# A change to a kernel

A Trainium2 kernel in raw Bass. Each change is traced through the code before it is run; then its result is given, and at the end why.

## The inputs

From the reference program:

~~~python
D_MODEL = 1024
BATCH = 1
SEQ = 512
DEPTH = 1
N_META = 16
CHUNK = 128
PAD_FRONT = CHUNK - N_META
D_MIX = D_MODEL
RET_HEADS = 4
RET_DK = D_MIX // 2 // RET_HEADS
RET_DV = D_MIX // 2 // RET_HEADS
MLSTM_HEADS = 4
MLSTM_DH = D_MIX // 2 // MLSTM_HEADS
CONV_K = 5
N_EXPERTS = 16
EC_CAPACITY = 2
D_FF = 128 * ((8 * D_MODEL // 3 + 127) // 128)
ROPE_BASE = 10000.0
EPS = 1e-6
NEG = -1e30
RET_QK = RET_HEADS * RET_DK
RET_V = RET_HEADS * RET_DV
ML_W = MLSTM_HEADS * MLSTM_DH
N_GATES = 4 * MLSTM_HEADS
PROJ_SIZES = (RET_QK, RET_QK, RET_V, RET_V, ML_W, ML_W, ML_W, ML_W, N_GATES)
PROJ_COLS = sum(PROJ_SIZES)
SPLIT_AT = tuple(int(s) for s in np.cumsum(PROJ_SIZES)[:-1])
N_MEM = 256
SSD_D_INNER = D_MODEL
SSD_HEAD_DIM = 64
SSD_HEADS = SSD_D_INNER // SSD_HEAD_DIM
SSD_GROUPS = 4
SSD_HEADS_PER_GROUP = SSD_HEADS // SSD_GROUPS
SSD_STATE = 128
SSD_CONV = 4
SSD_CHUNK = 128
SSD_CONV_DIM = SSD_D_INNER + 2 * SSD_GROUPS * SSD_STATE
DIL_HEADS_PER_GROUP = 4
def setup_inputs(seed=0):
    out = dict(first_inputs(seed))
    for name, value in second_inputs(seed + 1).items():
        if name != "x":
            out[name + "_2"] = value
    return out
def setup_inputs(seed=0):
    import zlib
    import numpy as np
    out = dict(_drawn_inputs(seed))
    spreads = {}
    factors = {'conv_b': 3.337,
     'dil_q_norm_w_2': 6.268,
     'dil_k_norm_w_2': 6.015,
     'mem_norm_w_2': 5.351,
     'mem_q_norm_w_2': 7.268,
     'mem_k_norm_w_2': 5.875,
     'ssd_conv_b_2': 8.0,
     'ssd_d_2': 8.0,
     'ssd_norm_w_2': 5.457,
     'norm_ffn_w_2': 3.942}
    for name, (base, spread) in spreads.items():
        noise = np.random.default_rng([zlib.crc32(name.encode()), seed]).standard_normal(out[name].shape)
        drawn = base * np.exp(spread * noise) if base else spread * noise
        out[name] = jnp.asarray(drawn.astype(out[name].dtype))
    for name, factor in factors.items():
        out[name] = (out[name] * factor).astype(out[name].dtype)
    return out
~~~

## The kernel

This version passes the check below. Parts that the changes do not touch are left out, as marked.

~~~python
from contextlib import ExitStack, contextmanager
import concourse.bass as bass
from concourse import mybir
ALU = mybir.AluOpType
ACT = mybir.ActivationFunctionType
F32 = mybir.dt.float32
I32 = mybir.dt.int32
U32 = mybir.dt.uint32
F32R = mybir.dt.float32r
AX_X = mybir.AxisListType.X
P = 128
D = 1024
KD = D // P
SEQ = 512
META = 16
TOK = SEQ + META
HALF = TOK // 2
EPS = 1e-6
NEG = -1e30
NT = SEQ // P
# ... lines 21 to 28 left out
REL_BASE = 400
REL_W = REL_BASE + TOK
EXPERTS = 16
CAP = 2 * TOK // EXPERTS
# ... lines 33 to 41 left out
class Stage:
    def __init__(self, nc, name):
        self.nc, self.name, self.stack = nc, name, ExitStack()
# ... lines 45 to 49 left out
    def sb(self, name, shape, dt=F32, side="left"):
        return self.stack.enter_context(self.nc.sbuf_tensor(f"{self.name}_{name}", shape, dt, side=side,
                                                            align_bytes=MATMUL_ALIGN if dt == F32R else 32))
    def ps(self, name, shape, dt=F32):
        return self.stack.enter_context(self.nc.psum_tensor(f"{self.name}_{name}", shape, dt))
    def sem(self, name):
        return self.nc.alloc_semaphore(f"{self.name}_{name}")
# ... lines 57 to 61 left out
    before = nc.snapshot_sems()
# ... lines 63 to 66 left out
        self.eng, self.sem, self.n = eng, sem, 0
    def issue(self, ins):
        self.n += 1
        ins.then_inc(self.sem, 1)
# ... lines 71 to 75 left out
def load(nc, name, pairs):
    with Stage(nc, name) as st:
        landed = st.sem("landed")
        with nc.Block() as block:
            @block.sync
            def _(sp):
                for dst, src in pairs:
                    sp.dma_start(dst, src).then_inc(landed, 16)
                sp.wait_ge(landed, 16 * len(pairs))
def normalise(nc, name, x, tiles, gain_col, ident, xT, gain_row=None, kept=None, feed=None, prime=False, loads=(), late_loads=(),
              ahead=None, tile_product=None, gain_in=None, tile_loads=None, side_loads=()):
# ... lines 87 to 90 left out
        inv = st.sb("inv", [P, n_tiles])
        rstd = st.sb("rstd", [P, n_tiles])
        squares = st.sb("squares", [P, D]) if kept is None else None
        scaled = st.sb("scaled", [P, 2, D]) if kept is None else None
        gained = st.sb("gained", [P, 2, KD, P]) if split and kept is None else None
        turned = st.ps("turned", [P, 2, D])
        x_in = [st.sem(f"x_in{n}") for n in range(n_tiles if tile_loads else 0)]
        gain_done, high_done = st.sem("gain_done"), st.sem("high_done")
        cleared, squared, inverted, rooted = (st.sem(s) for s in ("cleared", "squared", "inverted", "rooted"))
        scale_done, turn_done, evac_done = st.sem("scale_done"), st.sem("turn_done"), st.sem("evac_done")
        dve_order, loaded, late_in, side_in = (st.sem(s) for s in ("dve_order", "loaded", "late_in", "side_in"))
# ... lines 102 to 215 left out
                def _(pool):
                    feed.pool(pool)
# ... lines 218 to 268 left out
        self.col, self.rows, self.parts, self.tokens, self.after = col, rows, parts, tokens, after
        self.store, self.follow = store, follow
def token_jobs(tiles, width, emit, eng="act"):
# ... lines 272 to 275 left out
        tiles, 256, lambda nc, i, r, ps, n=n: nc.vector.tensor_tensor(
            x[:r, i, n * 256:(n + 1) * 256], x[:r, i, n * 256:(n + 1) * 256], ps, ALU.add), "dve"))
# ... lines 278 to 290 left out
    for _, job in jobs:
# ... lines 292 to 299 left out
        high_done, low_done, product_done = st.sem("high_done"), st.sem("low_done"), st.sem("product_done")
# ... lines 301 to 312 left out
            def _(sp):
                for c, (w, _, _) in enumerate(chunks):
                    if c >= 2:
                        sp.wait_ge(low_done, c - 1)
                    sp.dma_start(slot_of(raw, c), w).then_inc(raw_in[c % 2], 16)
# ... lines 318 to 358 left out
            def _(act):
                def split(c):
                    act.wait_ge(raw_in[c % 2], 16 * (c // 2 + 1))
                    act.copy(slot_of(high, c), slot_of(raw, c)).then_inc(high_done, 1)
                split_and_take_out(act, "act", split)
            @block.vector
            def _(dve):
                def split(c):
                    dve.wait_ge(high_done, c + 1)
                    dve.tensor_tensor(slot_of(low, c), slot_of(raw, c), slot_of(high, c).bitcast(F32),
                                      ALU.subtract).then_inc(low_done, 1)
                split_and_take_out(dve, "dve", split)
SIDES = 3
class Feed:
    def __init__(self, nc, st, name, chunks, banks=3, wide=256, k_max=KD, pause=(), lead=0, side=(NT, 256),
                 dve_first=False, ring=None, primed=False, offset=0, kept=None):
        self.nc, self.chunks, self.banks, self.dve_first = nc, chunks, banks, dve_first
        self.jobs = [(c, job) for c, (_, _, js, *_) in enumerate(chunks) for job in js]
        self.first, self.last = {}, {}
        for n, (c, _) in enumerate(self.jobs):
# ... lines 379 to 382 left out
        for n, (_, job) in enumerate(self.jobs):
# ... lines 384 to 392 left out
        self.n_chunks, self.ticks = len(chunks), self.when[-1] + banks + 3
        self.begin = self.end = 0
        self.at = {"pe": 0, "act": 0, "dve": 0, "pool": 0, "sp": 0}
# ... lines 396 to 405 left out
        self.high_done, self.low_done, self.product_done = (
            st.sem(f"{name}_{s}") for s in ("high_done", "low_done", "product_done"))
# ... lines 408 to 428 left out
    def allot(self, ticks):
        assert all(a == self.end for a in self.at.values()), self.at
        self.begin, self.end = self.end, min(self.end + ticks, self.ticks)
# ... lines 432 to 435 left out
    def deal(self, front, steps, tail):
        rest = self.end - self.begin - sum(front) - sum(tail)
        return front + tuple(rest * (k + 1) // steps - rest * k // steps for k in range(steps)) + tail
# ... lines 439 to 443 left out
        now = range(self.at[engine], stop)
        self.at[engine] = max(self.at[engine], stop)
# ... lines 446 to 451 left out
        kp, nk, cols = self.chunks[c][0].shape
# ... lines 453 to 466 left out
    def sp(self, sp, r=0, rounds=1):
# ... lines 468 to 562 left out
    def dve(self, dve, r=0, rounds=1):
        for t in self.share("dve", r, rounds):
            self.take_out(dve, "dve", self.job_at.get(t - self.lag))
            self.follow(dve, "dve", t)
# ... lines 567 to 583 left out
    def run(self, ticks=None, extra=None, last=None, first=None):
# ... lines 585 to 587 left out
            def _(sp):
                if extra is not None:
                    extra(sp)
                self.sp(sp)
                if last is not None:
                    last(sp)
            @block.scalar
            def _(act):
                self.act(act)
            @block.vector
            def _(dve):
                if first is not None:
                    first(dve)
                self.dve(dve)
            @block.gpsimd
            def _(pool):
                self.pool(pool)
            @block.tensor
            def _(pe):
                self.pe(pe)
    def load(self, name, pairs, ticks, before=None):
        landed = self.nc.alloc_semaphore(name + "_landed")
# ... lines 610 to 617 left out
def split_of(st, name, shape, side="left"):
# ... lines 619 to 621 left out
        high_done, low_done = st.sem("high_done"), st.sem("low_done")
        with nc.Block() as block:
            @block.scalar
            def _(act):
                for src, (high, _) in pairs:
                    act.copy(high, src).then_inc(high_done, 1)
            @block.vector
            def _(dve):
                for n, (src, (high, low)) in enumerate(pairs):
                    dve.wait_ge(high_done, n + 1)
                    dve.tensor_tensor(low, src, high.bitcast(F32), ALU.subtract).then_inc(low_done, 1)
                dve.wait_ge(low_done, len(pairs))
def head_moments(dve, order, var_ready, y, tiles, h, stats, moments, inv):
    n_t = len(tiles)
    cs, part = slice(h * n_t, (h + 1) * n_t), slice(h * P, (h + 1) * P)
    for n, (i, rows, _) in enumerate(tiles):
        order.issue(dve.bn_stats(stats[:rows, h * n_t + n, :], y[:rows, i, part]))
    order.settle()
    for n, (i, rows, _) in enumerate(tiles):
# ... lines 641 to 645 left out
    n_t, part = len(tiles), slice(h * P, (h + 1) * P)
    dve.wait_ge(root_ready, h + 1)
    for n, (i, rows, _) in enumerate(tiles):
# ... lines 649 to 652 left out
    for whole, rows in ((slice(0, NT), P), (slice(NT, NT + 1), META)):
# ... lines 654 to 657 left out
    scale = float(P) ** -0.5
# ... lines 659 to 661 left out
    deal = feed.deal((2, 1, 1), steps, (1, 2, 2, 2))
    keys_ring = 4
    with Stage(nc, "ret") as st:
        cos = st.sb("cos", [P, TOK])
        sin = st.sb("sin", [P, TOK])
# ... lines 667 to 676 left out
        inv = st.sb("inv", [P, n_t * HEADS])
        scores = st.ps("scores", [P, 2, 1024])
        mixed = st.ps("mixed", [P, 2, 512])
        landed, gn_in, trig_in, rot_half, rotated, arg_done = (
            st.sem(s) for s in ("landed", "gn_in", "trig_in", "rot_half", "rotated", "arg_done"))
        exp_done, decay_ready, scored, weighted_ready, key_mixed, mix_out = (
            st.sem(s) for s in ("exp_done", "decay_ready", "scored", "weighted_ready", "key_mixed", "mix_out"))
        var_ready, root_ready, dve_order, act_order = (
            st.sem(s) for s in ("var_ready", "root_ready", "dve_order", "act_order"))
# ... lines 686 to 702 left out
            def _(pool):
                feed.pool(pool)
# ... lines 705 to 878 left out
        run = st.sb("run", [HEADS, 2, TOK])
        rows4 = st.sb("rows4", [HEADS, 4, TOK])
        top = st.sb("top", [HEADS, 2, TOK])
        turned = st.ps("turned", [P, len(ALL_TILES), 16])
        moved, abs_done, soft_done, rows_done, turn_done, copied, stored, dve_order, act_order = (
            st.sem(s) for s in ("moved", "abs_done", "soft_done", "rows_done", "turn_done", "copied", "stored",
                                "dve_order", "act_order"))
        first = COLS_1["gate_b"][0]
# ... lines 887 to 937 left out
            def _(pool):
                feed.pool(pool)
# ... lines 940 to 965 left out
            def _(dve):
                for ap in aps:
                    dve.memset(ap, value).then_inc(done, 1)
                dve.wait_ge(done, len(aps))
def mlstm(nc, io, qk, v1, mo, y, g_col, exp_col, max_dram, feed, mo_last, ident, ymT, rqk_load):
    scale = float(P) ** -0.5
# ... lines 972 to 975 left out
    deal = feed.deal((), steps, (1, 1, 1, 1, 1, 1))
# ... lines 977 to 989 left out
        inv = st.sb("inv", [P, n_t * HEADS])
        scores = st.ps("scores", [P, 2, 1024])
        mixed = st.ps("mixed", [P, 2, 512])
        landed, scored, raw_ready, exp_ready, weight_ready, key_mixed, mix_out = (
            st.sem(s) for s in ("landed", "scored", "raw_ready", "exp_ready", "weight_ready", "key_mixed", "mix_out"))
        head_ready, turn_done, turn_high, turn_low, rqk_in = (
            st.sem(s) for s in ("head_ready", "turn_done", "turn_high", "turn_low", "rqk_in"))
        var_ready, root_ready, gn_in, dve_order = (
            st.sem(s) for s in ("var_ready", "root_ready", "gn_in", "dve_order"))
# ... lines 999 to 1041 left out
            def _(pool):
                feed.pool(pool)
# ... lines 1044 to 1239 left out
def turn_rows(nc, name, x, tiles, ident, xT, k_tiles=KD, feed=None):
    split = isinstance(xT, tuple)
    with Stage(nc, name) as st:
        turned = st.ps("turned", [P, 2, D])
        turn_done, high_done, taken = st.sem("turn_done"), st.sem("high_done"), st.sem("taken")
# ... lines 1245 to 1262 left out
            def _(act):
                for n in range(len(tiles)):
                    if split:
                        act.wait_ge(turn_done, n + 1)
                        act.copy(part(xT[0], n), turned_of(n)).then_inc(high_done, 1)
                    if feed is not None:
                        feed.act(act, n, len(tiles))
# ... lines 1270 to 1283 left out
                def _(pool):
                    feed.pool(pool)
                @block.sync
                def _(sp):
                    feed.sp(sp)
# ... lines 1289 to 1293 left out
        total = st.sb("total", [P, n_t])
# ... lines 1295 to 1300 left out
        turned = st.ps("turned", [P, 1024])
        taken = st.sem("taken")
        u_stored, h_stored, logits_done, shifted, exp_done, aff_done, turn_done, idx_done, slot_turned = (
            st.sem(s) for s in ("u_stored", "h_stored", "logits_done", "shifted", "exp_done", "aff_done",
                                "turn_done", "idx_done", "slot_turned"))
# ... lines 1306 to 1319 left out
            def _(pool):
                for q in range(FF_AHEAD):
                    for half in range(2):
                        pool.wait_ge(ring.high_done, 2 * q + half + 1)
                        ring.make_low(pool, q, half).then_inc(ring.low_done, 1)
# ... lines 1325 to 1374 left out
            def _(act):
                act.wait_ge(shifted, 1)
                act.activation(logits[:, :, :], logits[:, :, :], ACT.Exp).then_inc(exp_done, 1)
                for q in range(FF_RING):
                    act.wait_ge(ring.raw_in[q], 16)
                    for half in range(2):
                        act.copy(ring.half_of(ring.high, q, half), ring.half_of(ring.raw, q, half)
                                 ).then_inc(ring.high_done, 1)
FF_CHUNK = 512
FF_CHUNKS = [(c, min(FF_CHUNK, D_FF - c)) for c in range(0, D_FF, FF_CHUNK)]
# ... lines 1385 to 1418 left out
    def load(self, sp, e, q):
        kind, c = FF_BLOCKS[q]
        first, width = FF_CHUNKS[c]
        src = self.tensors[kind][bass.ds(e, 1)].squeeze(0)[:, KD * first:KD * (first + width)]
        sp.dma_start(self.slot_of(self.raw, q)[:, 0:KD * width], src).then_inc(self.raw_in[q % FF_RING], 16)
# ... lines 1424 to 1485 left out
            def _(sp):
                def loads(e, first):
                    for q in range(first, FF_NB):
                        sp.wait_ge(low_done, (e * FF_NB + q) * 2 + 2)
                        ring.load(sp, e, q)
                loads(0, FF_RING + FF_AHEAD)
                with sp.Fori(1, EXPERTS) as e:
                    loads(e, 0)
# ... lines 1494 to 1701 left out
            def columns(index, n):
                return w_in[:, :, index * 512 + n * 256:index * 512 + (n + 1) * 256]
# ... lines 1704 to 1736 left out
            def values(n):
                return token_jobs(ALL_TILES, 256, lambda nc, i, r, ps: nc.scalar.copy(
                    late["v1"][:r, i, 2 * n:2 * n + 2, 0:P], ps.rearrange("p (h e) -> p h e", h=2)))
# ... lines 1740 to 1839 left out
N_MEM = 256
# ... lines 1841 to 1852 left out
MEM_HD = 192
MEM_W = HEADS * MEM_HD
# ... lines 1855 to 1862 left out
PEER_HEADS = 8
PEER_KEYS = 128
PEER_TOP = 16
PEER_SLOTS = PEER_HEADS * PEER_TOP
# ... lines 1867 to 1919 left out
                def _(pe):
                    feed.pe(pe)
                @block.gpsimd
                def _(pool):
                    feed.pool(pool)
                @block.sync
                def _(sp):
                    feed.sp(sp)
# ... lines 1928 to 1972 left out
            def _(pool):
                feed.pool(pool)
            @block.tensor
            def _(pe):
                def turn(m, x, k_tiles):
                    if m >= 2:
                        pe.wait_ge(slot_free, m - 1)
                    for k in range(k_tiles):
                        last = pe.transpose(turned[:, m % 2, k * P:(k + 1) * P], x[:, k * P:(k + 1) * P], ident[:, :])
                    last.then_inc(turn_done, 1)
# ... lines 1983 to 2180 left out
            def _(act):
                order = InOrder(act, act_order)
                act.activation(a[:, :], cols[:SSD_HEADS, a_log:a_log + 1], ACT.Exp).then_inc(a_done, 1)
                act.wait_ge(abs_done, 1)
                order(act.activation(soft[:, :], soft[:, :], ACT.Exp, scale=-1.0))
                act.activation(soft[:, :], soft[:, :], ACT.Ln, bias=1.0).then_inc(soft_done, 1)
                feed.act(act)
            @block.gpsimd
            def _(pool):
                feed.pool(pool)
# ... lines 2191 to 2213 left out
            def _(sp):
                feed.sp(sp, 0, 2)
                sp.wait_ge(rows_done, 1)
                sp.dma_start(scratch, acum[:, :]).then_inc(stored, 16)
                feed.sp(sp, 1, 2)
                sp.wait_ge(stored, 16)
def ssd(nc, io, xbc, acum_dram, acum_col, x_dt, z, y, feed, z_end):
    ring = 2 * SSD_RATIO
    with Stage(nc, "ssd") as st:
# ... lines 2223 to 2227 left out
        scores = st.ps("scores", [P, 2, 512])
        mixed = st.ps("mixed", [P, 2, 512])
        landed, scored, raw_ready, arg_ready, exp_ready, weight_ready, mix_done, mix_out, dve_order = (
# ... lines 2231 to 2233 left out
        with nc.Block() as block:
# ... lines 2235 to 2252 left out
            def _(pool):
                feed.pool(pool)
# ... lines 2255 to 2271 left out
            def _(dve):
# ... lines 2273 to 2312 left out
                dve.wait_ge(mix_out, SSD_HEADS)
# ... lines 2314 to 2317 left out
            def _(pe):
                def score(g):
                    for n in range(NT):
                        m = g * NT + n
                        if m >= 2:
                            pe.wait_ge(raw_ready, m - 1)
                        pe.matmul(scores[:, m % 2, n * P:], xbc[:, KD + g, n * P:(n + 1) * P],
                                  xbc[:, KD + SSD_GROUPS + g, n * P:SEQ], start=True, stop=True
                                  ).then_inc(scored, 1)
                def mix(p):
                    pe.wait_ge(weight_ready, NT * (p + 1))
                    if p >= 2:
                        pe.wait_ge(mix_out, p - 1)
                    for i in range(NT):
                        for n in range(i + 1):
                            last = pe.matmul(mixed[:, p % 2, i * SSD_HD:(i + 1) * SSD_HD], weight[:, p % 2, n, i * P:(i + 1) * P],
                                             x_dt[:, n, p * SSD_HD:(p + 1) * SSD_HD], start=(n == 0), stop=(n == i))
                        last.then_inc(mix_done, 1)
                score(0)
                for p in range(SSD_HEADS):
                    feed.pe(pe, p, SSD_HEADS)
                    if p % SSD_RATIO == SSD_RATIO - 1 and p + 1 < SSD_HEADS:
# ... lines 2340 to 2357 stand in the diff
            def _(sp):
                sp.dma_start(pos_i[:, :], io["positions"]).then_inc(landed, 16)
                sp.dma_start(inv[:, :], io["c_inv"].partition_broadcast(P)).then_inc(landed, 16)
                feed.sp(sp)
                sp.wait_ge(landed, 32)
            @block.vector
            def _(dve):
# ... lines 2365 to 2372 stand in the diff
                    order(dve.tensor_scalar(t, t, magic, None, ALU.add))
                    order(dve.tensor_scalar(t, t, magic, None, ALU.subtract))
                    order(dve.scalar_tensor_tensor(r, t, -two_pi[0], ang[:, :, :], ALU.mult, ALU.add))
                    order(dve.scalar_tensor_tensor(r, t, -two_pi[1], r, ALU.mult, ALU.add))
                    order(dve.scalar_tensor_tensor(r, t, -two_pi[2], r, ALU.mult, ALU.add))
                    if w:
                        order(dve.tensor_scalar(r, r, 1.5707963267948966, None, ALU.add))
# ... lines 2380 to 2395 stand in the diff
                feed.act(act, 0, 4)
                act.wait_ge(reduced, 1)
                act.activation(rest[:, :, :, :], rest[:, :, :, :], ACT.Sin).then_inc(sines, 1)
                feed.act(act, 3, 4)
            @block.gpsimd
            def _(pool):
                feed.pool(pool)
            @block.tensor
            def _(pe):
                feed.pe(pe)
def attend(nc, name, units, ident, groups, wide, scale, s, pT, feed):
    n_u = len(units)
    rounds = n_u + 2
    with Stage(nc, name) as st:
        peak = st.sb("peak", [P, 2])
        total = st.sb("total", [P, 4])
        scores = st.ps("scores", [P, groups, 512])
        turned = st.ps("turned", [P, 2, 512])
        mixed = st.ps("mixed", [P, 512])
        scored, masked, peaked, exped, turn_done, turn_out, mix_done, mix_out, dve_order = (
            st.sem(x) for x in ("scored", "masked", "peaked", "exped", "turn_done", "turn_out", "mix_done",
                                "mix_out", "dve_order"))
        with nc.Block() as block:
            @block.tensor
            def _(pe):
                def score(u):
                    pieces, w, _, _, _ = units[u]
                    if u:
                        pe.wait_ge(masked, u)
# ... lines 2425 to 2427 left out
                    last.then_inc(scored, 1)
                def turn(u):
                    _, w, _, _, _ = units[u]
                    pe.wait_ge(exped, u + 1)
                    for g in range(groups):
                        m = u * groups + g
                        if m >= 2:
                            pe.wait_ge(turn_out, m - 1)
# ... lines 2436 to 2439 left out
                def mix(u):
                    _, w, _, values, out = units[u]
# ... lines 2442 to 2458 left out
            def _(dve):
                order = InOrder(dve, dve_order)
                for u in range(rounds):
                    if u < n_u:
                        _, w, mask, _, _ = units[u]
                        dve.wait_ge(scored, u + 1)
                        if u >= 2:
                            dve.wait_ge(turn_done, (u - 1) * groups)
                        now = s[u % 2][:, :, 0:w]
# ... lines 2468 to 2471 left out
                        dve.sem_inc(masked, 1)
                        order(dve.tensor_reduce(peak[:, u % 2:u % 2 + 1], now, mybir.AxisListType.XY, ALU.max))
                        dve.tensor_scalar(peak[:, u % 2:u % 2 + 1], peak[:, u % 2:u % 2 + 1], -1.0, None,
                                          ALU.mult).then_inc(peaked, 1)
                    if u >= 2:
                        v, out = u - 2, units[u - 2][4]
                        dve.wait_ge(mix_done, v + 1)
                        order(dve.reciprocal(total[:, v % 4:v % 4 + 1], total[:, v % 4:v % 4 + 1]))
                        dve.tensor_scalar(out, mixed[:, 0:out.shape[1]], total[:, v % 4:v % 4 + 1], None,
                                          ALU.mult).then_inc(mix_out, 1)
                    feed.dve(dve, u, rounds)
            @block.scalar
            def _(act):
                for u in range(rounds):
                    if 1 <= u <= n_u:
                        v, w = u - 1, units[u - 1][1]
                        if v >= 2:
                            act.wait_ge(mix_done, v - 1)
                        for g in range(groups):
                            m = v * groups + g
                            act.wait_ge(turn_done, m + 1)
                            act.copy(pT[v % 2][:, g, 0:w], turned[:, m % 2, 0:w]).then_inc(turn_out, 1)
                    if u < n_u:
                        w = units[u][1]
                        act.wait_ge(peaked, u + 1)
                        if u >= 4:
                            act.wait_ge(mix_out, u - 3)
                        now = s[u % 2][:, :, 0:w]
# ... lines 2500 to 2505 stand in the diff
            @block.sync
            def _(sp):
                feed.sp(sp)
def best16(dve, order, rows, n):
    for vals, where, x in rows:
# ... lines 2511 to 2524 left out
def query_scores(nc, io, x, hn, hnT, ident, v, ix, late, table):
    hc = 2 * PEER_HEADS
    ring = 3
    now = hc - LATE
    w_q = io["peer_w_query_2"][0].rearrange("(k p) c -> p k c", p=P)
    with Stage(nc, "query") as st:
# ... lines 2531 to 2534 left out
        scored, sc_taken = (st.sem(s) for s in ("scored", "sc_taken"))
        dve_order = InOrder(nc.vector, st.sem("best_order"))
        def job(c):
            def emit(nc, ps):
                if c >= ring:
                    nc.scalar.wait_ge(scored, c - ring + 1)
                return nc.scalar.copy(qT[:, c % ring, :], ps)
            def score(nc):
                if c >= 2:
                    nc.tensor.wait_ge(sc_taken, c - 1)
                for i in range(NT):
                    last = nc.tensor.matmul(ps_scores[:, c % 2, i * P:(i + 1) * P], qT[:, c % ring, i * P:(i + 1) * P],
                                            keys[:, c, :], start=True, stop=True)
                last.then_inc(scored, 1)
# ... lines 2549 to 2572 left out
G_TOK = 4
# ... lines 2574 to 2576 left out
G_KEYS = 8
G_LOADS = PEER_KEYS // G_KEYS
AB_RING = 4
LATE = 2
# ... lines 2581 to 3173 left out
            def _(pool):
                feed.pool(pool)
# ... lines 3176 to 3186 left out
def second_block(nc, io, x, h_dram, ident, out, dbg=None):
# ... lines 3188 to 3195 left out
    with Stage(nc, "b2") as st:
# ... lines 3197 to 3200 left out
        with Stage(nc, "branches") as br:
# ... lines 3202 to 3273 left out
            with Stage(nc, "ssdbuf") as s1:
# ... lines 3275 to 3282 left out
                def convolved(t):
                    def emit(nc, ps):
# ... lines 3285 to 3288 left out
                        for back in range(SSD_CONV):
                            j = SSD_CONV - 1 - back
                            tap = cols[:, w0 + t * SSD_CONV + j:w0 + t * SSD_CONV + j + 1]
                            if back == 0:
                                ins = nc.vector.tensor_scalar(a, ps, tap, cols[:, b0 + t:b0 + t + 1],
                                                              ALU.mult, ALU.add)
                            else:
                                nc.vector.wait_ge(conv_done, done + back - t)
                                ins = nc.vector.scalar_tensor_tensor(a[:, back:SEQ], ps[:, 0:SEQ - back], tap,
                                                                     a[:, back:SEQ], ALU.mult, ALU.add)
                            if j:
                                ins.then_inc(conv_done, 1)
# ... lines 3301 to 3317 left out
                ssd_feed = feed = Feed(nc, s1, "proj_ssd", chunks, lead=1, dve_first=True, ring=ring, kept=qkv_staging)
# ... lines 3319 to 3336 left out
                           gain_row[:, :], feed)
                feed.run()
                if dbg: dbg("y_ssd", y[:, :, :])
                y_ssd = y
            mq = br.sb("mq", [P, NT, MEM_W])
# ... lines 3342 to 3357 stand in the diff
                feed.allot(4)
                rope(nc, io, qkv[:, :, 0:2 * DIL_W].rearrange("p i (h e) -> p i h e", e=DIL_HD), feed)
                qkT = s1.sb("qkT", [P, 2 * DIL_W // P, SEQ])
                for a, part in enumerate(("turn_dil_q", "turn_dil_k")):
# ... lines 3362 to 3387 stand in the diff
                ssd_side = Stage(nc, "ssdside")
                ssdS = split_of(ssd_side, "ssdS", [P, KD, SEQ], side="right")
                mkv = s1.sb("mkv", [P, N_MEM // P, 2 * MEM_W])
                merged = s1.sb("merged", [P, KD, SEQ])
                q_gain = s1.sb("q_gain", [P, MEM_HD])
                k_gain = s1.sb("k_gain", [P, MEM_HD])
                gated, merged_high, merged_low = (s1.sem(s) for s in ("gated", "merged_high", "merged_low"))
                x_back = s1.sem("x_back")
# ... lines 3396 to 3418 left out
                units = [([[(mqT[a:a + n, t, i * P:(i + 1) * P], mkT[a:a + n, t, :]) for t, a, n in pieces_of(hd)]],
# ... lines 3420 to 3422 left out
                spare = [mkv[:, r % 2, r // 2 * N_MEM:(r // 2 + 1) * N_MEM].unsqueeze(1) for r in range(4)]
# ... lines 3424 to 3450 left out
def constants():
    import numpy as np
    f = np.float32
    half = P // 2
    inv = (f(10000.0) ** (-np.arange(half, dtype=f) / f(half))).astype(f)
# ... lines 3456 to 3464 stand in the diff
        "c_cos": np.concatenate([np.cos(ang)] * 2).astype(f),
        "c_sin": np.concatenate([-np.sin(ang), np.sin(ang)]).astype(f),
        "c_ahead": np.maximum(x, 0).astype(f),
        "c_behind": np.maximum(-x, 0).astype(f),
        "c_diag": (1.0 + (x == 0)).astype(f),
        "c_keep": np.stack([c >= p, c <= p], 1).astype(f),
# ... lines 3471 to 3484 left out
def layouts(inputs):
    import numpy as np
    cat = np.concatenate
    conv = channel_columns(inputs["conv_w"][0].T)
    gate_b = np.zeros((P, 4), np.float32)
    gate_b[:HEADS] = inputs["b_gates"][0].reshape(4, HEADS).T
    heads = np.zeros((P, 2), np.float32)
    heads[:SSD_HEADS, 0] = inputs["ssd_dt_bias_2"][0]
    heads[:SSD_HEADS, 1] = inputs["ssd_a_log_2"][0]
    return {
        "p_cols_2": np.ascontiguousarray(cat([
# ... lines 3496 to 3502 stand in the diff
        "mem_k_row": inputs["mem_k_norm_w_2"], "ffn_g_row_2": inputs["norm_ffn_w_2"],
        "mix_g_row_2": inputs["norm_mix_w_2"],
        "final_g_row": inputs["final_norm_g"].reshape(1, D),
        **{k: inputs[k] for k in ("mem_2", "w_in_2", "w_mem_kv_2", "w_ssd_br_2", "w_dil_br_2", "w_mem_br_2",
                                  "w_out_2", "peer_w_query_2", "peer_down_2")},
        **peer_tables(inputs),
# ... lines 3509 to 3530 left out
~~~

## The check

Each version is built for the chip and then run in the instruction-level simulator with its race detector on. The run must end, and the outputs must be finite and agree with the reference within bounds. A version can fail by a data race, a semaphore race, a deadlock, NaN or inf, wrong values, a read of memory that it has not written, or a refusal by the build. The simulator fills memory that was never written with NaN and refuses most reads of bytes that still belong to an earlier tile.

## Change 1, to the kernel above

~~~diff
--- before.py
+++ after.py
@@ -2340,18 +2340,18 @@
                         score(p // SSD_RATIO + 1)
                     mix(p)
 def rope(nc, io, qk, feed):
-    heads = 2 * DIL_HEADS
+    near, far = (0, DIL_J), (DIL_J, DIL_HEADS)
     two_pi = (6.28125, 0.00193500518798828125, 3.0199159819567e-07)
     magic = 1.5 * 2.0 ** 23
     pi = 3.1415925
     with Stage(nc, "rope") as st:
-        pos_i = st.sb("pos_i", [P, NT], I32)
-        pos = st.sb("pos", [P, NT])
+        pos_i = st.sb("pos_i", [P, 2 * NT], I32)
+        pos = st.sb("pos", [P, 2 * NT])
         inv = st.sb("inv", [P, ROT_HALF])
-        ang = st.sb("ang", [P, NT, ROT_HALF])
-        turns = st.sb("turns", [P, 2, NT, ROT_HALF])
-        rest = st.sb("rest", [P, 2, NT, ROT_HALF])
-        a, b, c, d = (st.sb(s, [P, heads, ROT_HALF]) for s in "abcd")
+        ang = st.sb("ang", [P, 2 * NT, ROT_HALF])
+        turns = st.sb("turns", [P, 2, 2 * NT, ROT_HALF])
+        rest = st.sb("rest", [P, 2, 2 * NT, ROT_HALF])
+        a, b, c, d = (st.sb(s, [P, NT, far[1] - far[0], ROT_HALF]) for s in "abcd")
         landed, reduced, sines, dve_order = (st.sem(s) for s in ("landed", "reduced", "sines", "dve_order"))
         with nc.Block() as block:
             @block.sync
@@ -2365,8 +2365,8 @@
                 order = InOrder(dve, dve_order)
                 dve.wait_ge(landed, 32)
                 order(dve.tensor_copy(pos[:, :], pos_i[:, :]))
-                order(dve.tensor_tensor(ang[:, :, :], pos[:, :].unsqueeze(2).broadcast_to([P, NT, ROT_HALF]),
-                                        inv[:, :].unsqueeze(1).broadcast_to([P, NT, ROT_HALF]), ALU.mult))
+                order(dve.tensor_tensor(ang[:, :, :], pos[:, :].unsqueeze(2).broadcast_to([P, 2 * NT, ROT_HALF]),
+                                        inv[:, :].unsqueeze(1).broadcast_to([P, 2 * NT, ROT_HALF]), ALU.mult))
                 for w in range(2):
                     t, r = turns[:, w, :, :], rest[:, w, :, :]
                     order(dve.tensor_scalar(t, ang[:, :, :], 0.15915494309189535, 0.25 * w, ALU.mult, ALU.add))
@@ -2380,16 +2380,19 @@
                     order(dve.tensor_scalar(r, r, pi, -pi, ALU.min, ALU.max))
                 dve.sem_inc(reduced, 1)
                 dve.wait_ge(sines, 1)
-                for i in range(NT):
-                    x1, x2 = qk[:, i, :, 0:ROT_HALF], qk[:, i, :, ROT_HALF:ROT]
-                    sin = rest[:, 0, i, :].unsqueeze(1).broadcast_to([P, heads, ROT_HALF])
-                    cos = rest[:, 1, i, :].unsqueeze(1).broadcast_to([P, heads, ROT_HALF])
-                    order(dve.tensor_tensor(a[:, :, :], x1, cos, ALU.mult))
-                    order(dve.tensor_tensor(b[:, :, :], x2, sin, ALU.mult))
-                    order(dve.tensor_tensor(c[:, :, :], x2, cos, ALU.mult))
-                    order(dve.tensor_tensor(d[:, :, :], x1, sin, ALU.mult))
-                    order(dve.tensor_tensor(x1, a[:, :, :], b[:, :, :], ALU.subtract))
-                    order(dve.tensor_tensor(x2, c[:, :, :], d[:, :, :], ALU.add))
+                for which in range(2):
+                    for sorted_by, (lo, hi) in enumerate((near, far)):
+                        heads, n = slice(which * DIL_HEADS + lo, which * DIL_HEADS + hi), hi - lo
+                        tiles = slice(sorted_by * NT, (sorted_by + 1) * NT)
+                        x1, x2 = qk[:, :, heads, 0:ROT_HALF], qk[:, :, heads, ROT_HALF:ROT]
+                        sin = rest[:, 0, tiles, :].unsqueeze(2).broadcast_to([P, NT, n, ROT_HALF])
+                        cos = rest[:, 1, tiles, :].unsqueeze(2).broadcast_to([P, NT, n, ROT_HALF])
+                        order.issue(dve.tensor_tensor(a[:, :, 0:n, :], x1, cos, ALU.mult))
+                        order.issue(dve.tensor_tensor(b[:, :, 0:n, :], x2, sin, ALU.mult))
+                        order.issue(dve.tensor_tensor(c[:, :, 0:n, :], x2, cos, ALU.mult))
+                        order(dve.tensor_tensor(d[:, :, 0:n, :], x1, sin, ALU.mult))
+                        order.issue(dve.tensor_tensor(x1, a[:, :, 0:n, :], b[:, :, 0:n, :], ALU.subtract))
+                        order(dve.tensor_tensor(x2, c[:, :, 0:n, :], d[:, :, 0:n, :], ALU.add))
                 feed.dve(dve)
             @block.scalar
             def _(act):
@@ -2500,6 +2503,194 @@
                         act.activation(now, now, ACT.Exp, bias=peak[:, u % 2:u % 2 + 1],
                                        accum_out=total[:, u % 4:u % 4 + 1]).then_inc(exped, 1)
                     feed.act(act, u, rounds)
+            @block.gpsimd
+            def _(pool):
+                feed.pool(pool)
+            @block.sync
+            def _(sp):
+                feed.sp(sp)
+def attend_dilated(nc, qkT, qkv, mask, ident, s, pT, dilS, feed):
+    units = [(i, j) for i in range(NT) for j in range(DIL_J)]
+    n_u = len(units)
+    main = n_u + 2
+    scale = float(DIL_HD) ** -0.5
+    half = SEQ // 2
+    ends = 6
+    deal = feed.deal((), main, (2, 1, 1, 1, 1, 1))
+    with Stage(nc, "dil") as st:
+        top = st.sb("top", [P, 2, 2])
+        less = st.sb("less", [P, 2, NT, DIL_J])
+        total = st.sb("total", [P, 2, NT, DIL_J])
+        o = qkv[:, :, SEQ:2 * SEQ].rearrange("p i (b c) -> p b i c", b=2)
+        share, part = qkv[:DIL_J, 0:2, 2 * SEQ:3 * SEQ], qkv[:DIL_J, 2:4, 2 * SEQ:3 * SEQ]
+        least = st.sb("least", [DIL_J, SEQ])
+        scores = st.ps("scores", [P, 2, 512])
+        turned = st.ps("turned", [P, 2, 512])
+        mixed = st.ps("mixed", [P, 512])
+        scored, masked, peaked, exped, turn_done, turn_out, mix_done, mix_out, dve_order = (
+            st.sem(x) for x in ("scored", "masked", "peaked", "exped", "turn_done", "turn_out", "mix_done",
+                                "mix_out", "dve_order"))
+        rows_turned, apart, shares_exp, shares_done, cols_turned, scaled, joined, high_done = (
+            st.sem(x) for x in ("rows_turned", "apart", "shares_exp", "shares_done", "cols_turned", "scaled", "joined",
+                                "high_done"))
+        def keys_of(i):
+            return (0, 1) if i == 0 else (i - 1, i)
+        def channels(g, j):
+            head = g * DIL_J + j
+            return slice(head % 2 * DIL_HD, (head % 2 + 1) * DIL_HD), head // 2
+        def values(g, j, n):
+            first = 2 * DIL_W + (g * DIL_J + j) * DIL_HD
+            return qkv[:, n, first:first + DIL_HD]
+        def columns(by, i):
+            return slice(i * P, (i + 1) * P) if by == 0 else slice(i, SEQ, NT)
+        with nc.Block() as block:
+            @block.tensor
+            def _(pe):
+                def score(u):
+                    i, j = units[u]
+                    if u >= 2:
+                        pe.wait_ge(masked, u - 1)
+                    first = keys_of(i)[0] * P
+                    for g, (k0, k1, at) in enumerate(((first, first + half, 0), (i * P, (i + 1) * P, half),
+                                                      (i * P, (i + 1) * P, half + P))):
+                        ch, k = channels(g, j)
+                        last = pe.matmul(scores[:, u % 2, at:at + k1 - k0], qkT[ch, k, i * P:(i + 1) * P],
+                                         qkT[ch, DIL_W // P + k, k0:k1], start=True, stop=True)
+                    last.then_inc(scored, 1)
+                def turn(u):
+                    pe.wait_ge(exped, u + 1)
+                    if u >= 2:
+                        pe.wait_ge(turn_out, u - 1)
+                    for n in range(4):
+                        last = pe.transpose(turned[:, u % 2, n * P:(n + 1) * P], s[u % 2][:, n * P:(n + 1) * P],
+                                            ident[:, :])
+                    last.then_inc(turn_done, 1)
+                def mix(u):
+                    i, j = units[u]
+                    pe.wait_ge(turn_out, u + 1)
+                    if u >= 2:
+                        pe.wait_ge(mix_out, u - 1)
+                    n0, n1 = keys_of(i)
+                    at = u % 2 * 2 * DIL_HD
+                    for by, pair in enumerate(((values(0, j, n0), values(0, j, n1)), (values(1, j, i), values(2, j, i)))):
+                        for n, v in enumerate(pair):
+                            last = pe.matmul(mixed[:, at + by * DIL_HD:at + (by + 1) * DIL_HD],
+                                             pT[u % 2][:, (2 * by + n) * P:(2 * by + n + 1) * P], v,
+                                             start=(n == 0), stop=(n == 1))
+                    last.then_inc(mix_done, 1)
+                for u in range(main):
+                    if u < n_u:
+                        score(u)
+                    if 1 <= u <= n_u:
+                        turn(u - 1)
+                    if u >= 2:
+                        mix(u - 2)
+                    feed.pe(pe, u, deal)
+                pe.wait_ge(masked, n_u)
+                pe.wait_ge(turn_out, n_u)
+                for to, stat in ((scores, less), (turned, total)):
+                    for by in range(2):
+                        for i in range(NT):
+                            last = pe.transpose(to[:DIL_J, by, columns(by, i)], stat[:, by, i, :], ident[:, :])
+                last.then_inc(rows_turned, 1)
+                feed.pe(pe, main, deal)
+                feed.pe(pe, main + 1, deal)
+                pe.wait_ge(shares_done, 1)
+                pe.wait_ge(mix_out, n_u)
+                for by in range(2):
+                    for i in range(NT):
+                        at = (by * NT + i) * DIL_J
+                        last = pe.transpose(mixed[:, at:at + DIL_J], share[:, by, columns(by, i)],
+                                            ident[:DIL_J, :DIL_J])
+                last.then_inc(cols_turned, 1)
+                feed.pe(pe, main + 2, deal)
+                pe.wait_ge(scaled, 2)
+                for k in range(2):
+                    for by in range(2):
+                        for i in range(NT):
+                            last = pe.matmul(scores[:, k, columns(by, i)], o[:, by, i, k * P:(k + 1) * P], ident[:, :],
+                                             start=(by == 0 and i == 0), stop=(by == 1 and i == NT - 1))
+                    last.then_inc(joined, 1)
+                for r in range(main + 3, len(deal)):
+                    feed.pe(pe, r, deal)
+            @block.vector
+            def _(dve):
+                order = InOrder(dve, dve_order)
+                for u in range(main):
+                    if u < n_u:
+                        i, j = units[u]
+                        dve.wait_ge(scored, u + 1)
+                        if u >= 2:
+                            dve.wait_ge(turn_done, u - 1)
+                        now = s[u % 2]
+                        order(dve.scalar_tensor_tensor(now, scores[:, u % 2, :], scale, mask[:, 1 if i else 0, :],
+                                                       ALU.mult, ALU.add))
+                        dve.sem_inc(masked, 1)
+                        order(dve.tensor_reduce(top[:, u % 2, :], now.rearrange("p (b w) -> p b w", b=2), AX_X, ALU.max))
+                        dve.tensor_scalar(less[:, :, i, j], top[:, u % 2, :], -1.0, None, ALU.mult).then_inc(peaked, 1)
+                    if u >= 2:
+                        v = u - 2
+                        i, j = units[v]
+                        dve.wait_ge(mix_done, v + 1)
+                        at = v % 2 * 2 * DIL_HD
+                        dve.tensor_copy(o[:, :, i, j * DIL_HD:(j + 1) * DIL_HD],
+                                        mixed[:, at:at + 2 * DIL_HD].rearrange("p (b e) -> p b e", b=2)
+                                        ).then_inc(mix_out, 1)
+                    feed.dve(dve, u, deal)
+                dve.wait_ge(rows_turned, 1)
+                order(dve.tensor_copy(least[:, :], scores[:DIL_J, 0, :]))
+                order(dve.tensor_tensor(least[:, :], least[:, :], scores[:DIL_J, 1, :], ALU.min))
+                for by in range(2):
+                    dve.tensor_tensor(share[:, by, :], least[:, :], scores[:DIL_J, by, :], ALU.subtract).then_inc(apart, 1)
+                feed.dve(dve, main, deal)
+                dve.wait_ge(shares_exp, 1)
+                order(dve.tensor_tensor(part[:, :, :], share[:, :, :], turned[:DIL_J, :, :], ALU.mult))
+                order(dve.tensor_tensor(least[:, :], part[:, 0, :], part[:, 1, :], ALU.add))
+                order(dve.reciprocal(least[:, :], least[:, :]))
+                dve.tensor_tensor(share[:, :, :], share[:, :, :], least[:, :].unsqueeze(1).broadcast_to([DIL_J, 2, SEQ]),
+                                  ALU.mult).then_inc(shares_done, 1)
+                feed.dve(dve, main + 1, deal)
+                dve.wait_ge(cols_turned, 1)
+                dve.wait_ge(mix_out, n_u)
+                for by in range(2):
+                    whole = o[:, by, :, :].rearrange("p i (j e) -> p i j e", e=DIL_HD)
+                    cols = mixed[:, by * NT * DIL_J:(by + 1) * NT * DIL_J].rearrange("p (i j) -> p i j", i=NT)
+                    dve.tensor_tensor(whole, whole, cols.unsqueeze(3).broadcast_to([P, NT, DIL_J, DIL_HD]), ALU.mult
+                                      ).then_inc(scaled, 1)
+                feed.dve(dve, main + 2, deal)
+                for k in range(2):
+                    dve.wait_ge(high_done, k + 1)
+                    dve.tensor_tensor(dilS[1][:, k, :], scores[:, k, :], dilS[0][:, k, :].bitcast(F32), ALU.subtract)
+                for r in range(main + 3, len(deal)):
+                    feed.dve(dve, r, deal)
+            @block.scalar
+            def _(act):
+                for u in range(main):
+                    if 1 <= u <= n_u:
+                        v = u - 1
+                        if v >= 2:
+                            act.wait_ge(mix_done, v - 1)
+                        act.wait_ge(turn_done, v + 1)
+                        act.copy(pT[v % 2], turned[:, v % 2, :]).then_inc(turn_out, 1)
+                    if u < n_u:
+                        i, j = units[u]
+                        act.wait_ge(peaked, u + 1)
+                        for by in range(2):
+                            now = s[u % 2][:, by * half:(by + 1) * half]
+                            ins = act.activation(now, now, ACT.Exp, bias=less[:, by, i, j:j + 1],
+                                                 accum_out=total[:, by, i, j:j + 1])
+                        ins.then_inc(exped, 1)
+                    feed.act(act, u, deal)
+                feed.act(act, main, deal)
+                act.wait_ge(apart, 2)
+                act.activation(share[:, :, :], share[:, :, :], ACT.Exp).then_inc(shares_exp, 1)
+                feed.act(act, main + 1, deal)
+                feed.act(act, main + 2, deal)
+                for k in range(2):
+                    act.wait_ge(joined, k + 1)
+                    act.copy(dilS[0][:, k, :], scores[:, k, :]).then_inc(high_done, 1)
+                for r in range(main + 3, len(deal)):
+                    feed.act(act, r, deal)
             @block.gpsimd
             def _(pool):
                 feed.pool(pool)
@@ -3342,16 +3533,21 @@
             dilS = split_of(br, "dilS", [P, dil_k, SEQ])
             with Stage(nc, "dilbuf") as s1:
                 qkv = s1.sb("qkv", [P, NT, 3 * DIL_W])
-                y = x[:, NT, :].rearrange("p (i c) -> p i c", i=NT)
                 q_gain = s1.sb("q_gain", [P, DIL_HD])
                 k_gain = s1.sb("k_gain", [P, DIL_HD])
-                mask = s1.sb("mask", [P, len(DIL), SEQ])
+                mask = s1.sb("mask", [P, 2, SEQ])
                 feed = gate_feed
                 feed.attach(s1)
-                feed.load("load_dil", [(qkv[:, :, :], qkv_dram.rearrange("i p c -> p i c")),
-                                       (q_gain[:, :], io["dil_q_row"].partition_broadcast(P)),
-                                       (k_gain[:, :], io["dil_k_row"].partition_broadcast(P)),
-                                       (mask[:, :, :], io["c_dilated"])], 7, ssd_feed.all_stored)
+                by_place = qkv_dram.rearrange("i p c -> p i c")
+                by_rest = qkv_dram.rearrange("i p c -> (i p) c").rearrange("(p r) c -> p r c", r=NT)
+                pairs = []
+                for a in range(3):
+                    near, far = a * DIL_W, a * DIL_W + DIL_J * DIL_HD
+                    pairs += [(qkv[:, :, near:far], by_place[:, :, near:far]),
+                              (qkv[:, :, far:near + DIL_W], by_rest[:, :, far:near + DIL_W])]
+                feed.load("load_dil", pairs + [(q_gain[:, :], io["dil_q_row"].partition_broadcast(P)),
+                                               (k_gain[:, :], io["dil_k_row"].partition_broadcast(P)),
+                                               (mask[:, :, :], io["c_dilated"])], 7, ssd_feed.all_stored)
                 feed.allot(8)
                 rms_groups(nc, "norm_dqk", [qkv[:, i, a * DIL_W:(a + 1) * DIL_W] for a in range(2) for i in range(NT)],
                            DIL_HEADS, DIL_HD, [q_gain[:, :]] * NT + [k_gain[:, :]] * NT, feed)
@@ -3362,26 +3558,9 @@
                     feed.allot(1)
                     turn_rows(nc, part, qkv[:, :, a * DIL_W:(a + 1) * DIL_W], SEQ_TILES, ident,
                               qkT[:, a * 6:(a + 1) * 6, :], DIL_W // P, feed)
-                units = []
-                for i in range(NT):
-                    w = (i + 1) * P
-                    for j in range(DIL_J):
-                        pieces = []
-                        for g in range(len(DIL)):
-                            head = g * DIL_J + j
-                            a = (head % 2) * DIL_HD
-                            pieces.append([(qkT[a:a + DIL_HD, head // 2, i * P:(i + 1) * P],
-                                            qkT[a:a + DIL_HD, 6 + head // 2, 0:w])])
-                        units.append((pieces, w, mask[:, :, SEQ - w:SEQ],
-                                      (lambda g, n, j=j: qkv[:, n, 2 * DIL_W + (g * DIL_J + j) * DIL_HD:
-                                                             2 * DIL_W + (g * DIL_J + j + 1) * DIL_HD]),
-                                      y[:, i, j * DIL_HD:(j + 1) * DIL_HD]))
-                spare = [qkv[:, r, 0:2 * DIL_W].rearrange("p (g w) -> p g w", g=len(DIL)) for r in range(NT)]
-                feed.allot(20)
-                attend(nc, "dil", units, ident, len(DIL), SEQ, float(DIL_HD) ** -0.5, spare[0:2], spare[2:4], feed)
-                feed.run()
-                if dbg: dbg("y_dil", y[:, :, :])
-                turn_rows(nc, "turn_dil", y, SEQ_TILES, ident, dilS, dil_k)
+                spare = [qkv[:, r, 0:SEQ] for r in range(NT)]
+                feed.allot(feed.ticks)
+                attend_dilated(nc, qkT, qkv, mask, ident, spare[0:2], spare[2:4], dilS, feed)
             free_semaphores(nc, branch_sems)
             normed.stack.close()
             with own_semaphores(nc), Stage(nc, "merge") as s1:
@@ -3456,9 +3635,10 @@
     ang = np.arange(TOK, dtype=f)[None, :] * inv[:, None]
     x = np.arange(REL_W)[None, :] - REL_BASE - np.arange(P)[:, None]
     p, c = np.arange(P)[:, None], np.arange(P)[None, :]
-    back = p + SEQ - P - np.arange(SEQ)[None, :]
-    dilated = np.stack([np.where((back >= 0) & (back <= window) & (back % step == 0), 0.0, NEG)
-                        for window, step in DIL], 1)
+    band = lambda back: np.where((back >= 0) & (back <= DIL[0][0]), 0.0, NEG)
+    alike = [np.where((c <= p) & ((p - c) % (step // NT) == 0), 0.0, NEG) for _, step in DIL[1:]]
+    dilated = np.stack([np.concatenate([band(p - c), np.full((P, P), NEG)] + alike, axis=1),
+                        np.concatenate([band(p + P - c), band(p - c)] + alike, axis=1)], 1)
     inv2 = np.exp(f(-np.log(500000.0) * (2.0 / ROT)) * np.arange(ROT_HALF, dtype=f)).astype(f)
     return {
         "c_ident": np.eye(P, dtype=f),
@@ -3496,7 +3676,8 @@
             channel_columns(inputs["norm_mix_w_2"][0]), channel_columns(inputs["mem_norm_w_2"][0]),
             channel_columns(inputs["ssd_conv_w_2"][0].T).reshape(P, -1), channel_columns(inputs["ssd_conv_b_2"][0]),
             heads], axis=1)),
-        "positions": np.ascontiguousarray(inputs["positions_2"][0].reshape(NT, P).T),
+        "positions": np.ascontiguousarray(cat([inputs["positions_2"][0].reshape(NT, P).T,
+                                               inputs["positions_2"][0].reshape(P, NT)], axis=1)),
         "sub_keys": np.ascontiguousarray(inputs["peer_sub_keys_2"][0].reshape(-1, PEER_KEYS, P).transpose(2, 0, 1)),
         "ssd_d_row": inputs["ssd_d_2"], "ssd_g_row": inputs["ssd_norm_w_2"], "dil_q_row": inputs["dil_q_norm_w_2"],
         "dil_k_row": inputs["dil_k_norm_w_2"], "mem_q_row": inputs["mem_q_norm_w_2"],
~~~

### Trace

1. Hunks in order.
- `rope`: `pos_i`, `pos`, `ang`, `turns` and `rest` go from NT to 2*NT. `a`..`d` become [P, NT, far heads, ROT_HALF]. The rotation loops over `which` and two head ranges.
- `attend_dilated` is new: SBUF `top`, `less`, `total`, `least`; views `o`, `share`, `part` of `qkv`; PSUM `scores` (2 banks), `turned` (2), `mixed` (1); 17 semaphores.
- Caller: `mask` becomes [P, 2, SEQ], loads become six strided pairs, `y` goes, `allot(feed.ticks)` replaces `allot(20)` plus `feed.run()` and `turn_dil`.
- Constants: `c_dilated` has two rows of 512. `positions` gains [P, NT] sorted by remainder.

2. Rope. Can a rewrite of `a` overtake its reader? The products of one range end in `order(...)` on `d`, and the two outputs end in `order(...)` on `x2`. With `issue` counting and the call settling, the next range starts after all reads. Head ranges are 0:4, 4:12, 12:16, 16:24 of 24 heads, and `tiles` picks 0:4 or 4:8 of `rest`. Each operand has three free dimensions, and partition starts agree. `pos_i` is filled by the DMA under `landed`, whose count stays 32. This closes.

3. Loads. `by_rest` gives row p, place r = token 4p+r. Columns 0:256 of each of q, k and v are by place, and 256:768 by remainder. The positions reshape (P, NT) gives the same 4p+r. All 2304 columns are written. `pairs` has 6+3 entries; the body of `Feed.load` is left out.

4. Space. `scores` 2 + `turned` 2 + `mixed` 1 = 5 banks, where the old call had 3+2+1 = 6, so the feed's banks still fit. In `qkv`, s and pT use columns 0:512, `o` uses 512:1024, and `share`/`part` use 1024:1536 of tiles 0:2 and 2:4 on four partitions. V starts at 1536. Q and K were already turned into `qkT`, so no live bytes are lost.

5. `scores`, `turned`, s and pT in the loop. n_u = 16, main = 18.
- u=0, 1: no wait, banks 0 and 1. u=2: `masked` >= 1, so unit 0's bank has been read. u=15: `masked` >= 14, unit 13 read. `masked` is raised after a settled `order`.
- s: DVE at u waits `turn_done` >= u-1, so `turn(u-2)` has read the slot.
- `turned`: `turn_out` >= u-1. pT: `mix_done` >= v-1. Each frees index u-2.
- Row tiles: head % 2 = j % 2 for every g, so the three score matmuls of one unit use one row tile and one bank. No collision of row tiles there.

6. `mixed` in the loop. It is one [P, 512] fp32 tensor, 2 KiB, one bank. The halves are `at = u % 2 * 2 * DIL_HD`: columns 0:128 and 128:256. PE waits `pe.wait_ge(mix_out, u - 1)`, which frees the same half, from unit u-2. Is the read of unit u-1, from the other half of the same bank, ordered before `mix(u)`?
- u=1: no `mix_out` wait. PE needs `turn_out` >= 2. DVE copies unit 0 out in its round 2, after `peaked` for unit 2.
- In PE round 3: `score(3)` needs `masked` >= 2, `turn(2)` needs `exped` >= 3, then `mix(1)`. `exped` 3 follows `peaked` 3, which DVE issues before its copy of unit 0. No wait therefore includes that copy.
- u=8: `mix_out` >= 7 covers units 0..6. Unit 7's copy is in DVE round 9, after `peaked` 10; PE round 10 needs `exped` 10 only. Still open.
- u=15: `mix_out` >= 14, unit 14 open.
Bytes differ, yet bank and quadrants agree. The Trainium skill's PSUM page says that two engines on one bank and quadrant collide even at disjoint columns, and asks for waits by bank. The usual time gap is an exp, four transposes and feed work; that makes a real overlap unlikely but orders nothing.

7. Could the feed supply the edge? `feed.dve(dve, u, deal)` follows the copy, and `feed.pe` of the same round is before the next mix. An edge would need PE to wait on DVE ticks of that very round. Those lines are left out; rounds may also hold few or no ticks, so such an edge cannot be relied upon.

8. After the loop. PE waits `masked` 16 and `turn_out` 16. The last `less` write is behind `peaked` 16, then `exped` 16, then `turn`. `total` is behind `exped`, on a FIFO engine. Transposes write rows 0:4 of `scores` and `turned`; the stride-4 fp32 output covers tokens i, i+4, .... DVE takes at most one PSUM tensor per instruction: `least` with `scores[..1]`, `share` with `turned`.

9. Arithmetic. `less` = -max, `least` = -global max, so exp(`least` - `less_b`) is the right weight; times `total`, summed, inverted. `cols` index (by*NT+i)*DIL_J matches the writer. PE waits `shares_done` and `mix_out` 16 before reusing `mixed`, so that reuse is ordered.

10. Join. Is the missing `start` a fault? For bank k only by=0, i=0 has it. It clears the bank's bits; i=1..3 overwrite where clear, and by=1 adds at stride 4 over all 512 set columns. Correct. ACT waits `joined` k+1, DVE `high_done` k+1; PE's bank 1 work does not touch bank 0.

11. Masks. Tile 0 has band(p-c) and a blocked half; others band(p+P-c), band(p-c). The far groups drop their window test. `DIL` is left out, so its windows cannot be checked; finite row maxima hold since the diagonal is open.

12. Feed rounds: 18 + 6 = 24 entries, visited once by PE, DVE and ACT. ACT deals round `main` before waiting on `apart`, DVE after raising it, and PE before `shares_done`. No cycle shows in printed lines.

13. Weighing. The only fault found is step 6: PE writes and DVE reads of one bank with no ordering, from unit 1 onward. It depends on bank-granular checking, since bytes do not overlap; the timing gap could let it pass. The unseen windows rank second. The forecast is a bank-level race at `mixed`, with sizeable doubt.

Verdict before the run: it fails with a data race (chance of passing: 46 in 100).

### Result

The version failed with a data race.

~~~text
PsumBankConflict: PSUM bank conflict (core 0): PE WRITE(dil_mixed) and the earlier DVE READ(dil_mixed) both use PSUM bank 6, partitions 0-31, and nothing orders them: the earlier instruction is DVE instruction #1766 and engine PE is only synchronized with DVE instructions through #1765.
Prior Instruction I-12643 : DVE TensorCopy wait:S[dil_mix_done]>=1 out=[dt.float32@dilbuf_qkv_set+512:[[9216, 128], [256, 2], [1, 64]]] in=[dt.float32@dil_mixed_set:[[512, 128], [1, 128]]]  update:S[dil_mix_out]++1
Current Instruction I-12008 :  PE Matmult wait:S[dil_turn_out]>=2 out=[dt.float32@dil_mixed_set+128:[[512, 128], [1, 64]]] in=[dt.float32@dilbuf_qkv_set+1600:[[9216, 128], [1, 64]], dt.float32@dilbuf_qkv_set+6912:[[9216, 128], [1, 128]]] start_tensor_calc=True stop_tensor_calc=False tile_size=(128, 128) tile_position=(0, 0) 
~~~

## Trying a fix

Step 6 found this. `I-12008` writes `dil_mixed_set+128` after `S[dil_turn_out]>=2`: it is `mix(1)`. `I-12643`, DVE #1766, is unit 0's copy, while PE knows DVE only through #1765. PE must wait for every earlier unit's copy, since both halves share bank 6.

~~~diff
--- before.py
+++ after.py
@@ -2569,6 +2569,6 @@
                     i, j = units[u]
                     pe.wait_ge(turn_out, u + 1)
-                    if u >= 2:
-                        pe.wait_ge(mix_out, u - 1)
+                    if u >= 1:
+                        pe.wait_ge(mix_out, u)
                     n0, n1 = keys_of(i)
                     at = u % 2 * 2 * DIL_HD
~~~

Before `mix(u)` PE now waits for copies 0 to u-1, so no read of `mixed` stays open. Copy u-1 stands in DVE round u+1 and needs only `mix(u-1)`, from PE round u+1, so the printed lines give no cycle; copy u follows the wait through `mix_done`. Other PSUM reuse is ordered by bank. Space is unchanged. What remains is a hidden fault: unprinted `DIL` windows, feed rounds, or the unwaited last writes of `dilS[1]`. Chance of passing: 77 in 100.

The patched version passed the check.

The run confirms that waiting for all earlier copies orders `mixed` by bank and closes no cycle in the simulator; the patched version was not run on a chip. It cures the fault, giving up the overlap of `mix(u)` with unit u-1's copy. The forecast's "needs only `mix(u-1)`" is false: in that DVE round `dve.wait_ge(scored, u + 1)` and `dve.wait_ge(turn_done, u - 1)` come first for units still to be masked, though earlier PE lines satisfy both.

## Why change 1 failed

The deciding rule is in the Trainium skill's PSUM page: order two engines by bank and quadrant, not by address. A wait that lags by two units protects slots in two banks, as for `scores` and `turned`; it does not protect two slots that share one bank and quadrant. Before the change `attend` also had a one-bank `mixed`; its wait in `mix` stands in left-out lines, so a wait for each earlier read there is only likely. On a chip an actual overlap raises PSUM_COLLISION and can spoil the read. Nothing in the code excludes it, and how often it would occur was not measured.

The trace in hindsight. Step 6 decided it: the absent wait at unit 1 gives exactly the reported pair. Recounted, its u=8 and u=15 cases hold too. Its "usual time gap" of an exp and four transposes does not hold at u=15: PE round 17 has no `turn`, so only feed work and the waits `turn_out` >= 16 and `mix_out` >= 14 can stand between `mix(14)` and `mix(15)`. Its "unlikely" therefore has no support there.

Step 13 is false in "the timing gap could let it pass": the message objects because "nothing orders them", whatever the gap. Its doubt over bank-granular checking is settled, since columns 0:128 and 128:192 are disjoint and were still refused.

Step 7 rested on left-out feed lines; the result shows that they give no edge for unit 1. Steps 11 and 12 also leaned on unprinted lines. The dropped far-window test in step 11 stands unchanged in the patched version, which passed, so it breaks no bound of this check.

To carry over. When a change double-buffers a PSUM tile written by PE and read by another engine with a lag-two wait, compute the byte offset and the partitions of each slot: where two slots share a 2 KiB bank and a 32-partition quadrant, the previous unit's read must be ordered before the write as well.
